# A change to a kernel

A Trainium2 kernel in raw Bass. Each change is traced through the code before it is run; then its result is given, and at the end why.

## The inputs

From the reference program:

~~~python
D_MODEL = 2048
BATCH = 1
SEQ = 256
DEPTH = 1
N_HEADS = 16
N_KV_HEADS = 4
HEAD_DIM = 128
Q_PER_KV = N_HEADS // N_KV_HEADS
Q_BLOCK = 128
ROPE_THETA = 10000.0
GRID_W = 64
ATTN_Q_DIM = N_HEADS * HEAD_DIM
ATTN_KV_DIM = N_KV_HEADS * HEAD_DIM
N_FOURIER_GROUPS = 4
FOURIER_GROUP_DIM = 256
FOURIER_DIM = N_FOURIER_GROUPS * FOURIER_GROUP_DIM
IN_PROJ_DIM = ATTN_Q_DIM + 2 * ATTN_KV_DIM + FOURIER_DIM + 2 * D_MODEL
N_GROUPS = 4
EXPERTS_PER_GROUP = 8
N_EXPERTS = N_GROUPS * EXPERTS_PER_GROUP
TOP_K_IN_GROUP = 2
EXPERT_FF = 512
NORM_EPS = 1e-6
kernel_name = "hybrid_gqa_fnet_hmoe_block"
_drawn_inputs = setup_inputs
def setup_inputs(seed: int = 0) -> dict:
    key = jax.random.key(seed)
    ks = jax.random.split(key, 24)
    f32 = jnp.float32
    def w(k, shape, fan_in, mult=1.0):
        return jax.random.normal(k, shape, f32) * (mult * fan_in ** -0.5)
    def gain(k, shape):
        return 1.0 + 0.05 * jax.random.normal(k, shape, f32)
    return {
        "x": jax.random.normal(ks[0], (BATCH, SEQ, D_MODEL), f32),
        "c": jax.random.normal(ks[1], (BATCH, D_MODEL), f32),
        "w_ada": w(ks[2], (D_MODEL, 6 * D_MODEL), D_MODEL, 0.5),
        "b_ada": 0.02 * jax.random.normal(ks[3], (6 * D_MODEL,), f32),
        "g_pre_mix": gain(ks[4], (D_MODEL,)),
        "g_post_mix": gain(ks[5], (D_MODEL,)),
        "w_in": w(ks[6], (D_MODEL, IN_PROJ_DIM), D_MODEL),
        "q_norm_g": gain(ks[7], (HEAD_DIM,)),
        "k_norm_g": gain(ks[8], (HEAD_DIM,)),
        "w_attn_out": w(ks[9], (ATTN_Q_DIM, D_MODEL), ATTN_Q_DIM),
        "w_fourier_out": w(ks[10], (FOURIER_DIM, D_MODEL), FOURIER_DIM),
        "w_mix_out": w(ks[11], (D_MODEL, D_MODEL), D_MODEL),
        "g_pre_ffn": gain(ks[12], (D_MODEL,)),
        "g_post_ffn": gain(ks[13], (D_MODEL,)),
        "w_group_router": w(ks[14], (D_MODEL, N_GROUPS), D_MODEL),
        "b_group_router": 0.01 * jax.random.normal(ks[15], (N_GROUPS,), f32),
        "w_expert_router": w(ks[16], (D_MODEL, N_EXPERTS), D_MODEL),
        "b_expert_router": 0.01 * jax.random.normal(ks[17], (N_EXPERTS,), f32),
        "w_exp_gate": w(ks[18], (N_EXPERTS, D_MODEL, EXPERT_FF), D_MODEL),
        "w_exp_up": w(ks[19], (N_EXPERTS, D_MODEL, EXPERT_FF), D_MODEL),
        "w_exp_down": w(ks[20], (N_EXPERTS, EXPERT_FF, D_MODEL), EXPERT_FF),
    }
def setup_inputs(seed=0):
    import zlib
    import numpy as np
    out = dict(_drawn_inputs(seed))
    spreads = {}
    factors = {'q_norm_g': 2.812,
     'k_norm_g': 3.137,
     'g_post_ffn': 3.921,
     'b_group_router': 8.0,
     'b_expert_router': 5.041}
    for name, (base, spread) in spreads.items():
        noise = np.random.default_rng([zlib.crc32(name.encode()), seed]).standard_normal(out[name].shape)
        drawn = base * np.exp(spread * noise) if base else spread * noise
        out[name] = __import__('jax').numpy.asarray(drawn.astype(out[name].dtype))
    for name, factor in factors.items():
        out[name] = (out[name] * factor).astype(out[name].dtype)
    return out
~~~

## The kernel

This version passes the check below. Parts that the changes do not touch are left out, as marked.

~~~python
from contextlib import ExitStack
import concourse.bass as bass
from concourse import mybir
# ... lines 4 to 9 stand in the diff
D = 2048
SEQ = 256
TT = SEQ // P
KD = D // P
CW = 512
ND = D // CW
HD = 128
NH = 16
NKV = 4
HPC = CW // HD
FD = 1024
FG = 256
KF = FD // P
Q_CHUNKS = NH * HD // CW
# ... lines 24 to 35 left out
EPS = 1e-6
SCALE = float(HD) ** -0.5
FAR = 1e37
# ... lines 39 to 44 stand in the diff
class Order:
    def __init__(self, eng, sem, base=0):
        self.eng, self.sem, self.base, self.n = eng, sem, base, 0
# ... lines 48 to 51 left out
def build(nc, x, c, w_ada, b_ada, g_pre_mix, g_post_mix, w_in, q_norm_g, k_norm_g, w_attn_out, w_fourier_out,
          w_mix_out, g_pre_ffn, g_post_ffn, w_group_router, b_group_router, w_expert_router, b_expert_router,
          w_exp_gate, w_exp_up, w_exp_down, k_cos, k_sin, k_dft_tok, k_dft_ch, k_ident, k_upper, k_row, out):
    mods_dram = nc.dram_tensor("mods_scratch", (N_ADA, CW), F32, kind="Internal").ap()
    with ExitStack() as ctx:
        def sb(name, n, dt=F32):
# ... lines 58 to 69 stand in the diff
        ident = sb("ident", P)
        ones = sb("ones", SEQ)
        ones_row = ones[0:1, :]
        cos_t = sb("cos_t", TT * HD)
        sin_t = sb("sin_t", TT * HD)
        small = sb("small", 160)
        meta = sb("meta", 16, I32)
# ... lines 77 to 83 stand in the diff
        v_sb = r_kvf[:, 1024:2048].rearrange("p (t d) -> p t d", t=TT)
        f_sb = r_kvf[:, 2048:4096].rearrange("p (t d) -> p t d", t=TT)
        fT = r_kvf[:, 2048:4096].rearrange("p (k s) -> p k s", k=KF)
        g_pre = r_kvf[:, 0:D]
        h2T = r_kvf[:, :].rearrange("p (k s) -> p k s", k=KD)
        gate3 = gate[:, :].rearrange("p (t d) -> p t d", t=TT)
        a_row = gate[:, 0:CW]
        accs = [acc[:, j * CW:(j + 1) * CW] for j in range(2)]
# ... lines 92 to 96 left out
        ring3 = [r[:, :].rearrange("p (k n) -> p k n", k=HK) for r in ring]
# ... lines 98 to 104 left out
        cosg = [ring[5][:, 2048 + 256 * a:2304 + 256 * a].rearrange("p (t n) -> p t n", t=TT) for a in range(2)]
        sing = [ring[5][:, 2560 + 256 * a:2816 + 256 * a].rearrange("p (t n) -> p t n", t=TT) for a in range(2)]
        g_qk = ring[5][:, 3072:3072 + 2 * HD].rearrange("p (a n) -> p a n", a=2)
        probs = [ring[5][:, 2048 + 512 * b:2560 + 512 * b].rearrange("p (t s) -> p t s", t=TT) for b in range(2)]
# ... lines 109 to 115 stand in the diff
        cs = small[:, 0:KD]
        s_col = small[:, 16:32]
        ss = small[:, 32:40]
# ... lines 119 to 129 left out
        ao_v = w_attn_out.rearrange("(k p) n -> p k n", p=P)
        fo_v = w_fourier_out.rearrange("(k p) n -> p k n", p=P)
        mo_v = w_mix_out.rearrange("(k p) n -> p k n", p=P)
        x_v = x.rearrange("b (t p) d -> p (b t) d", p=P)
# ... lines 134 to 146 left out
        ga_ready = sem("ga_ready")
# ... lines 148 to 150 left out
        ada_sum_ready = sem("ada_sum_ready")
        ada_reduced = sem("ada_reduced")
        ada_row_out = sem("ada_row_out")
        row_stored = [sem(f"row_stored{s}") for s in range(2)]
# ... lines 155 to 159 left out
        tr_done = sem("tr_done")
        tr_out = sem("tr_out")
        slot_ready = [sem(f"slot_ready{s}") for s in range(RING)]
# ... lines 163 to 168 stand in the diff
        exp_done = sem("exp_done")
        probs_ready = sem("probs_ready")
        pt_done = sem("pt_done")
        pt_ready = sem("pt_ready")
        pv_done = sem("pv_done")
        attn_ready = sem("attn_ready")
# ... lines 175 to 178 left out
        mixed_ready = sem("mixed_ready")
# ... lines 180 to 216 left out
        acc_sumsq = sem("acc_sumsq")
# ... lines 218 to 220 left out
        halves = []
        owner = []
        pair_of, use_of = [], []
        def chunk(src, n, count, pair):
            for k in range(count):
                halves.append((src, k * HK, n))
                owner.append((len(pair_of), k == count - 1))
            use_of.append(pair_of.count(pair))
            pair_of.append(pair)
# ... lines 230 to 255 stand in the diff
                return ada_sum_ready, j + 1
            return ada_free[s], j + 1 - (2 * ND if s == ADA_SLOTS - 2 else 0)
        def ada_col(j):
            return (j % 2) * D + (j // 2) * CW if j < 2 * ND else j * CW
# ... lines 260 to 265 left out
        M_H, M_Q, M_MIX, M_H2 = 0, 2 * ND, 2 * ND + 2 * (Q_CHUNKS + 1), 4 * ND + 2 * (Q_CHUNKS + 1)
# ... lines 267 to 272 left out
                    body(i)
            return n_blk
        @block.sync
# ... lines 276 to 283 stand in the diff
            sp.dma_start(x3, x_v).then_inc(x_ready, 16)
            sp.dma_start(cs, c.rearrange("b (k p) -> p (b k)", p=P), allow_slow_non_contiguous=True).then_inc(c_ready, 16)
            sp.dma_start(ident[:, :], k_ident).then_inc(mod_consts, 16)
            sp.dma_start(b_all[0:N_ADA, :], b_ada.rearrange("(j n) -> j n", n=CW)).then_inc(mod_consts, 16)
            sp.dma_start(g_pre, bc_row(g_pre_mix)).then_inc(mod_consts, 16)
# ... lines 289 to 294 left out
            sp.dma_start(cos3, k_cos.rearrange("(t p) d -> p t d", p=P)).then_inc(rope_consts, 16)
            sp.dma_start(sin3, k_sin.rearrange("(t p) d -> p t d", p=P)).then_inc(rope_consts, 16)
            sp.dma_start(g_qk[:, 0, :], bc_row(q_norm_g)).then_inc(rope_consts, 16)
# ... lines 298 to 315 stand in the diff
                        sp.wait_ge(down_done, 2 * i + s - MIX_SLOTS - 1)
                    if s < MIX_SLOTS:
                        src = (w_exp_gate, w_exp_up)[s % 2]
                        half = s // 2
                        sp.dma_start(ring3[s], src[e, half * HK * P:(half + 1) * HK * P, :]
                                     .rearrange("(k p) n -> p k n", p=P)).then_inc(slot_ready[s], 16)
                    else:
                        n = s - MIX_SLOTS
                        for g in range(2):
                            sp.dma_start(ring3[s][:, g * KFF:(g + 1) * KFF, :],
                                         w_exp_down[e, :, (2 * g + n) * CW:(2 * g + n + 1) * CW]
                                         .rearrange("(k p) n -> p k n", p=P)).then_inc(slot_ready[s], 16)
# ... lines 328 to 330 left out
            sp.wait_ge(meta_ready, 1)
# ... lines 332 to 338 left out
        def _(pool):
# ... lines 340 to 345 left out
            for s in range(2):
                pool.wait_ge(row_stored[s], 16 * (N_ADA - 2 * ND) // 2)
# ... lines 348 to 355 left out
            pool.wait_ge(mixed_ready, 2 * ND)
# ... lines 357 to 360 left out
            pool.dma_start(upper, k_upper).then_inc(route_consts, 16)
            pool.dma_start(krow, bc_row(k_row)).then_inc(route_consts, 16)
            pool.wait_ge(h2_ready, 2)
# ... lines 364 to 370 stand in the diff
            o[0] += n
            return r_kvf[:, o[0] - n:o[0]]
        xg_flat = take(KD * SLOTS)
        xg = xg_flat.rearrange("p (k s) -> p k s", k=KD)
# ... lines 375 to 420 left out
        def _(pe):
            def gemm_steps(g, lhsT):
                pair, use = pair_of[g], use_of[g]
                mine = [r for r in range(N_HALVES) if owner[r][0] == g]
                if use:
                    pe.wait_ge(mm_out[pair], 2 * use)
                for hh, r in enumerate(mine):
                    slot = r % MIX_SLOTS
                    pe.wait_ge(slot_ready[slot], 16 * (r // MIX_SLOTS + 1))
                    for k in range(HK):
                        kk = hh * HK + k
                        end = kk == len(mine) * HK - 1
# ... lines 433 to 435 left out
                        if end:
                            last.then_inc(mm_done, 1)
                        elif k == HK - 1:
                            last.then_inc(slot_free[slot], 1)
                        yield
# ... lines 441 to 450 stand in the diff
            def reduce_row(j):
# ... lines 452 to 458 stand in the diff
                b = bank[4 + j % 2]
                cc = ada_col(j) // CW
# ... lines 461 to 466 stand in the diff
            first = [gemm_steps(G_IN[a], hT) for a in range(2)]
            for n in range(ND):
                for a in range(2):
                    if n:
                        if a == 0:
                            pe.wait_ge(tr_out, M_H + 2 * n)
# ... lines 473 to 478 left out
                    cc = ada_col(j) // CW
# ... lines 480 to 482 left out
                    for k in range(ADA_K):
                        kk = (ADA_SLOTS - 1) * ADA_K + k
# ... lines 485 to 503 left out
            for pair in range(2):
                pe.wait_ge(mm_out[pair], 8)
            pe.wait_ge(dft_ready, 32)
            for i in range(KF):
                if i >= 4:
                    pe.wait_ge(ab_ready[i % 2], (i - 4) // 2 + 1)
                for t in range(TT):
# ... lines 511 to 516 stand in the diff
                    pe.wait_ge(ab_ready[a], i // 2 + 1)
                if i < 4:
# ... lines 519 to 527 left out
            pe.wait_ge(tr_out, M_MIX)
            for a in range(2):
                pe.wait_ge(fT_ready[a], KF // 2)
# ... lines 531 to 546 left out
            def pv(h):
                pe.wait_ge(pt_ready, h + 1)
                if h >= 2:
                    pe.wait_ge(attn_ready, h - 1)
                for s in range(TT):
                    last = pe.matmul(bank[6 + h % 2][:, 0:SEQ], v_sb[:, s, (h // 4) * HD:(h // 4 + 1) * HD], pT[h % 2][:, s, :],
# ... lines 553 to 559 stand in the diff
            def fill(count):
                for _ in range(count):
                    next(gates, None)
            scores(0)
            for h in range(NH):
                if h + 1 < NH:
# ... lines 566 to 595 stand in the diff
                        for g in range(2):
                            last = pe.matmul(bank[2 + n][g * SLOTS:(g + 1) * SLOTS, :], p_mat[:, t, :],
                                             h2[:, t, (2 * g + n) * CW:(2 * g + n + 1) * CW], start=(t == 0), stop=(t == TT - 1),
# ... lines 599 to 605 left out
            pe.wait_ge(ada_row_out, N_ADA - 2 * ND)
# ... lines 607 to 626 left out
            pe.matmul(bank[5][:, 2 * NE:3 * NE], ones[:, 0:P], member[:, 1, :], start=False, stop=True).then_inc(ranks_done, 1)
# ... lines 628 to 630 left out
            pe.transpose(bank[4][0:NCAND, 128:256], flags, ident[:, :]).then_inc(flagsT_done, 1)
            pe.wait_ge(flagsT_ready, 1)
            pe.matmul(bank[4][:, 256:256 + NCAND], flagsT[0:NCAND, :], upper[0:NCAND, 0:NCAND], start=True, stop=True)\
              .then_inc(prefix_done, 1)
            def expert_block(i):
# ... lines 636 to 642 stand in the diff
                            last = pe.matmul(bank[0][a * SLOTS:(a + 1) * SLOTS, :], xg[:, kk, :], ring3[2 * half + a][:, k, :],
                                             start=(kk == 0), stop=(kk == KD - 1), skip_group_check=True)
                            if kk == HK - 1:
                                last.then_inc(slot_free[a], 1)
# ... lines 647 to 687 left out
        def _(act):
# ... lines 689 to 691 left out
            for t in range(TT):
                act.activation(h_tok[:, t, :], x3[:, t, :], ACT.Square, accum_out=ss[:, t:t + 1]).then_inc(sumsq_ready, 1)
            def root(dst, src, count, signal):
                act.activation(dst, src, ACT.Sqrt, bias=eps, scale=1.0 / count).then_inc(signal, 1)
# ... lines 696 to 698 left out
            def tr_copy(m, dst):
                act.wait_ge(tr_done, m + 1)
                act.activation(dst, bank[6 + m % 2][:, :].rearrange("p (b s) -> p b s", b=4), ACT.Copy).then_inc(tr_out, 1)
            def store_row(j):
                act.wait_ge(ada_reduced, j + 1)
# ... lines 704 to 709 stand in the diff
            for g in range(8):
                act.wait_ge(mm_done, g + 1)
                pair = pair_of[g]
                for t in range(TT):
                    src = bank[2 * pair + t][:, :]
                    if g <= Q_CHUNKS:
                        if g:
                            act.wait_ge(rope_done, 2 * (g - 1) + t + 1)
                        for hh in range(HPC):
                            act.activation(rope_junk[:, hh * HD:(hh + 1) * HD], src[:, hh * HD:(hh + 1) * HD], ACT.Square,
                                           accum_out=rms_q[:, t * HPC + hh:t * HPC + hh + 1])
                        dst = raw[:, t, :]
                    else:
                        dst = v_sb[:, t, :] if g == Q_CHUNKS + 1 else f_sb[:, t, (g - Q_CHUNKS - 2) * CW:(g - Q_CHUNKS - 1) * CW]
                    act.activation(dst, src, ACT.Copy).then_inc(mm_out[pair], 1)
                    if g <= Q_CHUNKS:
                        act.wait_ge(mm_out[pair], out_count(g, t))
# ... lines 727 to 730 left out
                if 1 <= g <= Q_CHUNKS + 1:
                    for t in range(TT):
                        dst = qT[:, 4 * (g - 1):4 * g, t * P:(t + 1) * P] if g <= Q_CHUNKS else kT[:, :, t * P:(t + 1) * P]
                        tr_copy(M_Q + 2 * (g - 1) + t, dst)
            def attn_copy(h):
                act.wait_ge(pv_done, h + 1)
                act.activation(qT[:, h, :], bank[6 + h % 2][:, 0:SEQ], ACT.Copy).then_inc(attn_ready, 1)
# ... lines 738 to 743 stand in the diff
            def gate_copy(n):
                act.wait_ge(mm_done, G_GA[n] + 1)
                for t in range(TT):
                    act.activation(ga_sb[:, t, n * CW:(n + 1) * CW], bank[4 + t][:, :], ACT.Copy).then_inc(mm_out[2], 1)
            for h in range(NH):
# ... lines 749 to 753 left out
                for t in range(TT):
                    b = 2 * (h % 2) + t
                    act.activation(probs[h % 2][:, t, :], bank[h % 2][:, t * SEQ:(t + 1) * SEQ], ACT.Exp,
# ... lines 757 to 788 stand in the diff
                    y = y1[:, t, n * CW:(n + 1) * CW]
                    act.activation(y, b, ACT.Copy).then_inc(mm_out[n % 2], 1)
                    act.wait_ge(mm_out[n % 2], out_count(G_MO[n], t))
                    act.activation(bank[6 + t][:, :], y, ACT.Square, accum_out=ss[:, t * ND + n:t * ND + n + 1]).then_inc(y1_ready, 1)
            act.wait_ge(y1_ready, 2 * ND)
            for t in range(TT):
                act.activation(junk4[:, t * ND:(t + 1) * ND], ss[:, t * ND:(t + 1) * ND], ACT.Copy, accum_out=rs[:, t:t + 1]).then_inc(y1_sum, 1)
            act.wait_ge(y1_sum, TT)
            root(rstd[:, 0:TT], rs[:, 0:TT], D, root_y)
            for t in range(TT):
                act.wait_ge(x1_ready, t + 1)
                act.activation(y1[:, t, :], x3[:, t, :], ACT.Square, accum_out=rs[:, t:t + 1]).then_inc(x1_sumsq, 1)
# ... lines 801 to 815 left out
            def gather_t_copy(v):
                for n in range(2):
                    act.wait_ge(gathered, 2 * v + n + 1)
                    act.activation(xg4[:, :, 4 * n:4 * n + 4, :], bank[6 + n][:, :].rearrange("p (k g s) -> p g k s", g=2, s=SLOTS),
                                   ACT.Copy).then_inc(xg_ready, 1)
            def expert_block(i):
                gather_copy(i + 1)
                act.wait_ge(st_done, i + 1)
                act.activation(s_mat, bank[4][:, 0:SEQ], ACT.Copy).then_inc(s_ready, 1)
# ... lines 825 to 828 left out
                for n in range(2):
                    act.wait_ge(down_done, 2 * i + n + 1)
                    act.activation(y_sb[:, n, :], bank[2 + n][:, :], ACT.Copy).then_inc(y_ready, 1)
# ... lines 832 to 834 left out
                expert_block(i)
            n_blk = further_blocks(act, expert_block)
# ... lines 837 to 843 stand in the diff
                act.wait_ge(out_ready, t + 1)
                act.dma_start(out_v[:, t, :], x3[:, t, :]).then_inc(out_stored, 16)
            act.wait_ge(out_stored, 32)
        @block.vector
        def _(dve):
            order = Order(dve, o_dve)
# ... lines 850 to 856 stand in the diff
                elif j >= 2:
                    dve.wait_ge(ada_reduced, j - 1)
                slots = ADA_SLOTS - 1 if j < 2 * ND else ADA_SLOTS
                for s in range(slots):
                    dve.wait_ge(*((ada_ready[s], 16 * (j + 1)) if j < 2 * ND else (ada_late[s], 16 * (j + 1 - 2 * ND))))
                    for k in range(ADA_K):
                        kk = s * ADA_K + k
                        if kk == 0:
                            ins = dve.tensor_scalar(a, ada3[s][:, k, :], s_col[:, kk:kk + 1], None, ALU.mult)
                        else:
                            ins = dve.scalar_tensor_tensor(a, ada3[s][:, k, :], s_col[:, kk:kk + 1], a, ALU.mult, ALU.add)
                        if k < ADA_K - 1:
                            order(ins)
                        elif s < slots - 1:
# ... lines 871 to 876 stand in the diff
                order(dve.tensor_scalar(h_tok[:, t, :], x3[:, t, :], rstd[:, t:t + 1], None, ALU.mult))
            dve.wait_ge(silu_c_ready, 1)
            dve.wait_ge(mod_consts, 48)
            for n in range(ND):
                ada_chunk(2 * n)
                ada_chunk(2 * n + 1)
                cols = slice(n * CW, (n + 1) * CW)
                dve.wait_ge(ada_reduced, 2 * n + 2)
                order(dve.scalar_tensor_tensor(a_row, bank[5][:, :], 1.0, g_pre[:, cols], ALU.add, ALU.mult))
                for t in range(TT):
                    order(dve.tensor_tensor(h_tok[:, t, cols], h_tok[:, t, cols], a_row, ALU.mult))
                    dve.tensor_tensor(h_tok[:, t, cols], h_tok[:, t, cols], bank[4][:, :], ALU.add).then_inc(h_ready, 1)
# ... lines 889 to 897 left out
            def rope(g, t):
# ... lines 899 to 918 left out
                dve.tensor_tensor(qr[:, t, :], qr[:, t, :], rope_tmp, ALU.add).then_inc(rope_done, 1)
            for g in range(8):
                for j in IN_ROWS.get(g, []):
                    ada_chunk(j)
# ... lines 923 to 928 stand in the diff
                if h >= 2:
                    dve.wait_ge(exp_done, 2 * (h - 1))
                order(dve.tensor_reduce(mx[:, b:b + 2], bank[h % 2][:, :].rearrange("p (t s) -> p t s", t=TT), AX_X, ALU.max))
                dve.tensor_scalar(nmx[:, b:b + 2], mx[:, b:b + 2], -SCALE, None, ALU.mult).then_inc(nmx_ready, 1)
# ... lines 933 to 944 left out
            for i in range(1, KF, 2):
                dve.wait_ge(f1_done, i + 1)
                dve.tensor_copy(ab[:, i, :], bank[i % 4][:, :]).then_inc(ab_ready[1], 1)
# ... lines 948 to 953 stand in the diff
                    row_max(h + 1)
# ... lines 955 to 987 stand in the diff
                dve.scalar_tensor_tensor(x3[:, t, :], y1[:, t, :], rstd[:, t:t + 1], x3[:, t, :], ALU.mult, ALU.add)\
                   .then_inc(x1_ready, 1)
            dve.wait_ge(x1_ready, TT)
            dve.wait_ge(rows_b, 16)
            dve.wait_ge(mm_done, G_MO[-1] + 1)
            for t in range(TT):
# ... lines 994 to 996 left out
                dve.tensor_tensor(h2[:, t, :], h2[:, t, :], rows[1], ALU.add).then_inc(h2_ready, 1)
# ... lines 998 to 1004 left out
            dve.tensor_copy(logitsT[0:NR, :], bank[4][0:NR, 0:SEQ]).then_inc(logitsT_ready, 1)
# ... lines 1006 to 1069 left out
            def expert_block(i):
# ... lines 1071 to 1083 left out
                for n in range(2):
                    for t in range(TT):
                        dve.wait_ge(scat_done, 4 * i + 2 * n + t + 1)
                        for g in range(2):
                            cols = slice((2 * g + n) * CW, (2 * g + n + 1) * CW)
# ... lines 1089 to 1145 left out
~~~

## The check

Each version is built for the chip and then run in the instruction-level simulator with its race detector on. The run must end, and the outputs must be finite and agree with the reference within bounds. A version can fail by a data race, a semaphore race, a deadlock, NaN or inf, wrong values, a read of memory that it has not written, or a refusal by the build. The simulator fills memory that was never written with NaN and refuses most reads of bytes that still belong to an earlier tile.

## Change 1, to the kernel above

~~~diff
--- before.py
+++ after.py
@@ -4,6 +4,7 @@
 ALU = mybir.AluOpType
 ACT = mybir.ActivationFunctionType
 F32 = mybir.dt.float32
+F32R = mybir.dt.float32r
 I32 = mybir.dt.int32
 AX_X = mybir.AxisListType.X
 P = 128
@@ -39,6 +40,9 @@
 MIX_SLOTS = 4
 RING = 6
 HK = 8
+GK = 2
+W_BUFS = HK // GK
+GPH = HK // GK
 ADA_SLOTS = 4
 ADA_K = KD // ADA_SLOTS
 N_ADA = 6 * ND
@@ -58,12 +62,19 @@
             return ctx.enter_context(nc.sbuf_tensor(name, [P, n], dt))
         def sem(name):
             return ctx.enter_context(nc.semaphore(name))
-        ring = [sb(f"ring{s}", HK * CW) for s in range(RING)]
+        def sb_twin(name, n):
+            with nc.sbuf_tensor(name, [P, n], F32) as plain:
+                pass
+            return plain, ctx.enter_context(nc.sbuf_tensor(name + "_parts", [P, n], F32R))
+        ring = [sb(f"ring{s}", HK * CW) for s in range(2)]
+        ring2, w_hi_all = sb_twin("ring2", HK * CW)
+        ring3_, w_lo_all = sb_twin("ring3", HK * CW)
+        ring += [ring2, ring3_] + [sb(f"ring{s}", HK * CW) for s in range(4, RING)]
         ada_w = sb("ada_w", ADA_SLOTS * ADA_K * CW)
-        x_sb = sb("x_sb", TT * D)
-        r_h = sb("r_h", KD * SEQ)
-        r_q = sb("r_q", KD * SEQ)
-        r_kvf = sb("r_kvf", KD * SEQ)
+        x_sb, x_parts = sb_twin("x_sb", TT * D)
+        r_h, h_parts = sb_twin("r_h", KD * SEQ)
+        r_q, q_parts = sb_twin("r_q", KD * SEQ)
+        r_kvf, kvf_parts = sb_twin("r_kvf", KD * SEQ)
         gate = sb("gate", TT * CW)
         acc = sb("acc", 2 * CW)
         b_all = sb("b_all", CW)
@@ -77,7 +88,7 @@
         bank = [ctx.enter_context(nc.psum_tensor(f"bank{b}", [P, CW], F32)) for b in range(8)]
         x3 = x_sb[:, :].rearrange("p (t d) -> p t d", t=TT)
         hT = r_h[:, :].rearrange("p (k s) -> p k s", k=KD)
-        y1 = r_h[:, :].rearrange("p (t d) -> p t d", t=TT)
+        y1 = r_q[:, :].rearrange("p (t d) -> p t d", t=TT)
         h_tok = r_q[:, :].rearrange("p (t d) -> p t d", t=TT)
         qT = r_q[:, :].rearrange("p (h s) -> p h s", h=NH)
         kT = r_kvf[:, 0:NKV * SEQ].rearrange("p (h s) -> p h s", h=NKV)
@@ -109,7 +120,14 @@
         pT = [ring[5][:, 3072 + 512 * b:3584 + 512 * b].rearrange("p (s q) -> p s q", s=TT) for b in range(2)]
         ga_sb = ring[4][:, :].rearrange("p (t d) -> p t d", t=TT)
         mixed = ring[5][:, :].rearrange("p (t d) -> p t d", t=TT)
-        mT = qT
+        def parts(t, k):
+            return t.rearrange("p (k s) -> p k s", k=k)
+        hT_hi, hT_lo = parts(x_parts[:, :], KD), parts(h_parts[:, :], KD)
+        fT_hi, fT_lo = parts(kvf_parts[:, 0:2048], KF), parts(kvf_parts[:, 2048:4096], KF)
+        aT_hi, aT_lo = parts(x_parts[:, :], KD), parts(q_parts[:, :], KD)
+        mT_hi, mT_lo = parts(h_parts[:, :], KD), parts(kvf_parts[:, :], KD)
+        w_hi = [w_hi_all[:, b * GK * CW:(b + 1) * GK * CW].rearrange("p (k n) -> p k n", k=GK) for b in range(W_BUFS)]
+        w_lo = [w_lo_all[:, b * GK * CW:(b + 1) * GK * CW].rearrange("p (k n) -> p k n", k=GK) for b in range(W_BUFS)]
         wr = gate[:, 0:KD * NR].rearrange("p (k n) -> p k n", k=KD)
         upper = gate[:, 576:704]
         krow = gate[:, 704:704 + k_row.shape[0]]
@@ -163,6 +181,13 @@
         slot_free = [sem(f"slot_free{s}") for s in range(RING)]
         mm_done = sem("mm_done")
         mm_out = [sem(f"mm_out{s}") for s in range(3)]
+        hi_ready = sem("hi_ready")
+        lo_ready = sem("lo_ready")
+        gran_done = sem("gran_done")
+        hT_hi_ready, fT_hi_ready, aT_hi_ready = sem("hT_hi_ready"), sem("fT_hi_ready"), sem("aT_hi_ready")
+        hT_lo_ready, fT_lo_ready, aT_lo_ready = sem("hT_lo_ready"), sem("fT_lo_ready"), sem("aT_lo_ready")
+        mT_lo_ready = sem("mT_lo_ready")
+        x_again = sem("x_again")
         rope_done = sem("rope_done")
         score_done = sem("score_done")
         nmx_ready = sem("nmx_ready")
@@ -230,26 +255,40 @@
             return len(pair_of) - 1
         G_IN = [chunk(w_in_v, n, 2, n % 2) for n in range(8)]
         G_GA = [chunk(w_in_v, 8 + n, 2, 2) for n in range(ND)]
-        G_AO = [chunk(ao_v, n, 2, n % 2) for n in range(ND)]
+        N_PLAIN = len(halves)
         G_GF, G_FO = [], []
         for n in range(ND):
             G_GF.append(chunk(w_in_v, 12 + n, 2, 0))
             G_FO.append(chunk(fo_v, n, 1, 1))
+        G_AO = [chunk(ao_v, n, 2, n % 2) for n in range(ND)]
         G_MO = [chunk(mo_v, n, 2, n % 2) for n in range(ND)]
         N_HALVES = len(halves)
-        assert N_HALVES % MIX_SLOTS == 0
-        MIX_USES = N_HALVES // MIX_SLOTS
+        N_GRAN = (N_HALVES - N_PLAIN) * GPH
+        PLAIN_USES = N_PLAIN // MIX_SLOTS
+        MIX_USES = [PLAIN_USES + (N_HALVES - N_PLAIN) // 2] * 2 + [PLAIN_USES] * 2
+        assert N_PLAIN % MIX_SLOTS == 0 and (N_HALVES - N_PLAIN) % 2 == 0
+        def gran_range(g):
+            mine = [r for r in range(N_HALVES) if owner[r][0] == g]
+            return (mine[0] - N_PLAIN) * GPH, (mine[-1] + 1 - N_PLAIN) * GPH
+        def ends_chunk(q):
+            return q % GPH == GPH - 1 and owner[N_PLAIN + q // GPH][1]
+        def gran_used(q):
+            if ends_chunk(q):
+                return mm_done, owner[N_PLAIN + q // GPH][0] + 1
+            return gran_done, sum(1 for v in range(q + 1) if not ends_chunk(v))
         def out_count(g, t):
             return 2 * use_of[g] + t + 1
         def frees(s, upto):
-            return sum(1 for r in range(s, upto + 1, MIX_SLOTS) if not owner[r][1])
+            return sum(1 for r in range(s, min(upto, N_PLAIN - 1) + 1, MIX_SLOTS) if not owner[r][1])
         def half_used(r):
             g, last = owner[r]
             return (mm_done, g + 1) if last else (slot_free[r % MIX_SLOTS], frees(r % MIX_SLOTS, r))
         IN_ROWS = {g: [2 * ND + g - 2] for g in range(2, 8)}
-        AO_ROWS = {n: [2 * ND + 6 + n] for n in range(ND)}
-        FO_ROWS = {0: [18, 19], 1: [20, 21], 2: [22], 3: [23]}
         N_IN_ROWS = len(IN_ROWS)
+        FOURIER_ROW = 2 * ND + N_IN_ROWS
+        HEAD_ROWS = {5: 15, 9: 16, 13: 17, NH: 18}
+        FO_ROWS = {0: [], 1: [19], 2: [20], 3: [21]}
+        AO_ROWS = {0: [22], 1: [23], 2: [], 3: []}
         def ada_slot_used(j, s):
             early = j < 2 * ND
             if s == (ADA_SLOTS - 2 if early else ADA_SLOTS - 1):
@@ -276,8 +315,11 @@
         def _(sp):
             def half_load(r):
                 src, k0, n = halves[r]
-                s = r % MIX_SLOTS
-                if r >= MIX_SLOTS:
+                u = r - N_PLAIN
+                s = r % MIX_SLOTS if u < 0 else u % 2
+                if u >= 2:
+                    sp.wait_ge(lo_ready, GPH * (u - 1))
+                elif r >= MIX_SLOTS:
                     sp.wait_ge(*half_used(r - MIX_SLOTS))
                 sp.dma_start(ring3[s], src[:, k0:k0 + HK, n * CW:(n + 1) * CW]).then_inc(slot_ready[s], 16)
             early_half = {1: 0, 2: 2, 4: 1, 5: 3}
@@ -298,18 +340,23 @@
             sp.dma_start(g_qk[:, 1, :], bc_row(k_norm_g)).then_inc(rope_consts, 16)
             for r in [MIX_SLOTS + 1] + list(range(MIX_SLOTS + 3, N_HALVES)):
                 half_load(r)
+                if r == N_PLAIN + gran_range(G_MO[0])[0] // GPH + 2:
+                    sp.wait_ge(mm_done, G_AO[-1] + 1)
+                    sp.dma_start(x3, x_v).then_inc(x_again, 16)
                 if r == 2 * MIX_SLOTS:
                     sp.dma_start(dft_tok, k_dft_tok.rearrange("(t p) n -> p t n", p=P)).then_inc(dft_ready, 16)
                     sp.dma_start(dft_ch, k_dft_ch.rearrange("(t p) n -> p t n", p=P)).then_inc(dft_ready, 16)
             def expert_load(e, i):
-                for s in range(RING):
+                for s in range(RING) if i is not None else (0, 1, 4, 5, 2, 3):
                     if i is None:
-                        if s < MIX_SLOTS:
-                            sp.wait_ge(*half_used(N_HALVES - MIX_SLOTS + s))
+                        if s < 2:
+                            sp.wait_ge(lo_ready, N_GRAN - GPH * (1 - s))
+                        elif s < MIX_SLOTS:
+                            sp.wait_ge(mm_done, G_MO[-1] + 1)
                         elif s == MIX_SLOTS:
                             sp.wait_ge(tr_done, M_H2)
                     elif s < 2:
-                        sp.wait_ge(slot_free[s], i + frees(s, N_HALVES - 1))
+                        sp.wait_ge(slot_free[s], i + frees(s, N_PLAIN - 1))
                     elif s < MIX_SLOTS:
                         sp.wait_ge(gu_done, i)
                     else:
@@ -364,7 +411,7 @@
             pool.dma_start(rows[2], bc_row(mod_row(5))).then_inc(rows_c, 16)
             pool.dma_start(rows[3], bc_row(g_post_ffn)).then_inc(rows_c, 16)
         acc_out = y1
-        h2 = h_tok
+        h2 = r_h[:, :].rearrange("p (t d) -> p t d", t=TT)
         gained = [ring[t][:, 0:D] for t in range(TT)]
         o = [0]
         def take(n):
@@ -441,10 +488,33 @@
             def gemm(g, lhsT):
                 for _ in gemm_steps(g, lhsT):
                     pass
+            def split_steps(g, hi, lo):
+                pair, use = pair_of[g], use_of[g]
+                first, after = gran_range(g)
+                pe.wait_ge(mm_out[pair], 2 * use)
+                for q in range(first, after):
+                    pe.wait_ge(lo_ready, q + 1)
+                    wh, wl = w_hi[q % W_BUFS], w_lo[q % W_BUFS]
+                    for k in range(GK):
+                        kk = (q - first) * GK + k
+                        end = q == after - 1 and k == GK - 1
+                        for t in range(TT):
+                            cols = slice(t * P, (t + 1) * P)
+                            b = bank[2 * pair + t][:, :]
+                            pe.matmul(b, hi[:, kk, cols], wh[:, k, :], start=(kk == 0), stop=False)
+                            pe.matmul(b, hi[:, kk, cols], wl[:, k, :], start=False, stop=False)
+                            last = pe.matmul(b, lo[:, kk, cols], wh[:, k, :], start=False, stop=end)
+                    last.then_inc(mm_done if end else gran_done, 1)
+                    yield
+            def split_gemm(g, hi, lo):
+                for _ in split_steps(g, hi, lo):
+                    pass
             def transposes(m, src, ready, value):
                 pe.wait_ge(ready, value)
                 if m >= 2:
                     pe.wait_ge(tr_out, m - 1)
+                if M_MIX + 2 <= m < M_H2 + 2:
+                    pe.wait_ge(mT_lo_ready, m - M_MIX - 1)
                 for b in range(4):
                     last = pe.transpose(bank[6 + m % 2][:, b * P:(b + 1) * P], src[:, b * P:(b + 1) * P], ident[:, :])
                 last.then_inc(tr_done, 1)
@@ -452,7 +522,7 @@
                 pe.wait_ge(ada_sum_ready, j + 1)
                 if j < 2 * ND + 2:
                     pe.wait_ge(h_ready, 2 * ND)
-                elif j - 2 * ND - N_IN_ROWS in (0, 1):
+                elif j in (19, 20):
                     pe.wait_ge(mm_out[2], 2 * ND)
                 else:
                     pe.wait_ge(ada_row_out, j - 2 * ND - 1)
@@ -461,6 +531,15 @@
                 pe.matmul(b[0:1, :], ones[:, 0:1], accs[j % 2], start=True, stop=False)
                 pe.matmul(b[0:1, :], ident[0:N_ADA, cc:cc + 1], b_all[0:N_ADA, :], start=False, stop=True)\
                   .then_inc(ada_reduced, 1)
+            def reduce_row_halves(j):
+                pe.wait_ge(ada_sum_ready, j + 1)
+                pe.wait_ge(ada_row_out, j - 2 * ND)
+                cc = ada_col(j) // CW
+                for b in range(2):
+                    dst, cols = bank[6 + b][0:1, SEQ:2 * SEQ], slice(b * SEQ, (b + 1) * SEQ)
+                    pe.matmul(dst, ones[:, 0:1], accs[j % 2][:, cols], start=True, stop=False)
+                    last = pe.matmul(dst, ident[0:N_ADA, cc:cc + 1], b_all[0:N_ADA, cols], start=False, stop=True)
+                last.then_inc(ada_reduced, 1)
             pe.wait_ge(ones_ready, 1)
             pe.wait_ge(mod_consts, 48)
             pe.wait_ge(silu_c_ready, 1)
@@ -511,6 +590,7 @@
                     last = pe.matmul(bank[i % 4][:, :], f_sb[:, t, i * P:(i + 1) * P], dft_tok[:, t, :],
                                      start=(t == 0), stop=(t == TT - 1))
                 last.then_inc(f1_done, 1)
+            reduce_row(FOURIER_ROW)
             for i in range(KF):
                 grp, cc = i // 2, i % 2
                 for a in range(2):
@@ -553,7 +633,7 @@
                                      start=(s == 0), stop=(s == TT - 1))
                 last.then_inc(pv_done, 1)
             def gate_steps():
-                pe.wait_ge(ada_row_out, N_IN_ROWS)
+                pe.wait_ge(ada_row_out, N_IN_ROWS + 1)
                 for g in G_GA:
                     yield from gemm_steps(g, hT)
             gates = gate_steps()
@@ -566,30 +646,51 @@
                     scores(h + 1)
                 fill(2)
                 probs_t(h)
+                if h in HEAD_ROWS:
+                    pe.wait_ge(attn_ready, h - 1)
+                    reduce_row_halves(HEAD_ROWS[h])
                 fill(1)
+                if h in HEAD_ROWS:
+                    pe.wait_ge(ada_row_out, HEAD_ROWS[h] - 2 * ND + 1)
                 if h >= 1:
                     pv(h - 1)
                 fill(1)
             pv(NH - 1)
             fill(1)
             pe.wait_ge(attn_ready, NH)
+            reduce_row_halves(HEAD_ROWS[NH])
             for n in range(ND):
-                gemm(G_AO[n], qT)
+                steps = split_steps(G_GF[n], hT_hi, hT_lo)
+                for k in range(0, KD, GK):
+                    if n == 0 and k % 4 == 0:
+                        pe.wait_ge(hT_lo_ready, k // 4 + 1)
+                    next(steps)
+                for _ in steps:
+                    pass
+                if n == 0:
+                    pe.wait_ge(fT_lo_ready, 1)
+                split_gemm(G_FO[n], fT_hi, fT_lo)
+                for j in FO_ROWS[n]:
+                    reduce_row(j)
+            pe.wait_ge(aT_lo_ready, 2)
+            for n in range(ND):
+                split_gemm(G_AO[n], aT_hi, aT_lo)
                 for j in AO_ROWS[n]:
-                    reduce_row(j)
-            for n in range(ND):
-                gemm(G_GF[n], hT)
-                gemm(G_FO[n], fT)
-                for j in FO_ROWS[n]:
                     reduce_row(j)
                 if n:
                     for t in range(TT):
                         transposes(M_MIX + 2 * (n - 1) + t, mixed[:, t, (n - 1) * CW:n * CW], mixed_ready, 2 * (n - 1) + t + 1)
+            steps = split_steps(G_MO[0], mT_hi, mT_lo)
+            pe.wait_ge(mT_lo_ready, 2 * (ND - 1))
+            for _ in range((ND - 1) * CW // P // GK):
+                next(steps)
             for t in range(TT):
                 transposes(M_MIX + 2 * (ND - 1) + t, mixed[:, t, (ND - 1) * CW:D], mixed_ready, 2 * (ND - 1) + t + 1)
-            pe.wait_ge(tr_out, M_H2)
-            for g in G_MO:
-                gemm(g, mT)
+            pe.wait_ge(mT_lo_ready, 2 * ND)
+            for _ in steps:
+                pass
+            for g in G_MO[1:]:
+                split_gemm(g, mT_hi, mT_lo)
             def gather():
                 for n in range(2):
                     for t in range(TT):
@@ -636,7 +737,7 @@
                 pe.wait_ge(xg_ready, 2 * i + 2)
                 for half in range(2):
                     for a in range(2):
-                        pe.wait_ge(slot_ready[2 * half + a], 16 * (i + 1 + MIX_USES))
+                        pe.wait_ge(slot_ready[2 * half + a], 16 * (i + 1 + MIX_USES[2 * half + a]))
                     for k in range(HK):
                         kk = half * HK + k
                         for a in range(2):
@@ -704,6 +805,13 @@
                 act.activation(accs[j % 2][0:1, :], bank[4 + j % 2][0:1, :], ACT.Copy).then_inc(ada_row_out, 1)
                 act.wait_ge(ada_row_out, j - 2 * ND + 1)
                 act.dma_start(mods_dram[j:j + 1, :], accs[j % 2][0:1, :]).then_inc(row_stored[j % 2], 16)
+            def store_row_halves(j):
+                act.wait_ge(ada_reduced, j + 1)
+                for b in range(2):
+                    last = act.activation(accs[j % 2][0:1, b * SEQ:(b + 1) * SEQ], bank[6 + b][0:1, SEQ:2 * SEQ], ACT.Copy)
+                last.then_inc(ada_row_out, 1)
+                act.wait_ge(ada_row_out, j - 2 * ND + 1)
+                act.dma_start(mods_dram[j:j + 1, :], accs[j % 2][0:1, :]).then_inc(row_stored[j % 2], 16)
             for n in range(ND):
                 for t in range(TT):
                     tr_copy(M_H + 2 * n + t, hT[:, 4 * n:4 * n + 4, t * P:(t + 1) * P])
@@ -738,6 +846,7 @@
             for i in range(0, KF, 2):
                 act.wait_ge(f1_done, i + 1)
                 act.activation(ab[:, i, :], bank[i % 4][:, :], ACT.Copy).then_inc(ab_ready[0], 1)
+            store_row(FOURIER_ROW)
             for i in range(0, KF, 2):
                 act.wait_ge(f2_done, i + 1)
                 act.activation(fT[:, i, :], bank[i % 4][:, 0:SEQ], ACT.Copy).then_inc(fT_ready[0], 1)
@@ -757,32 +866,61 @@
                                    bias=nmx[:, b:b + 1], scale=SCALE, accum_out=rs[:, b:b + 1]).then_inc(exp_done, 1)
                 if h >= 2:
                     attn_copy(h - 2)
+                if h in HEAD_ROWS:
+                    store_row_halves(HEAD_ROWS[h])
+                if h in (7, 8, 10, 11):
+                    p = (7, 8, 10, 11).index(h)
+                    act.activation(hT_hi[:, 4 * p:4 * p + 4, :], hT[:, 4 * p:4 * p + 4, :], ACT.Copy).then_inc(hT_hi_ready, 1)
             attn_copy(NH - 2)
             attn_copy(NH - 1)
             gate_copy(ND - 1)
+            splits = [0]
+            def split_upto(q):
+                while splits[0] < min(q, N_GRAN):
+                    v = splits[0]
+                    u, k = v // GPH, v % GPH * GK
+                    if v % GPH == 0:
+                        act.wait_ge(slot_ready[u % 2], 16 * (PLAIN_USES + u // 2 + 1))
+                    if v >= W_BUFS:
+                        act.wait_ge(*gran_used(v - W_BUFS))
+                    act.activation(w_hi[v % W_BUFS], ring3[u % 2][:, k:k + GK, :], ACT.Copy).then_inc(hi_ready, 1)
+                    splits[0] += 1
+            ahead = W_BUFS - 1
+            split_upto(W_BUFS)
+            act.activation(fT_hi, fT, ACT.Copy).then_inc(fT_hi_ready, 1)
+            store_row_halves(HEAD_ROWS[NH])
             act.wait_ge(mm_out[2], 2 * ND)
             for n in range(ND):
                 for t in range(TT):
                     v = ga_sb[:, t, n * CW:(n + 1) * CW]
                     act.activation(v, v, ACT.Sigmoid).then_inc(ga_ready, 1)
             for n in range(ND):
+                split_upto(gran_range(G_GF[n])[1] + ahead)
+                act.wait_ge(mm_done, G_GF[n] + 1)
+                for t in range(TT):
+                    if n:
+                        act.wait_ge(mm_out[1], out_count(G_FO[n - 1], t))
+                    act.activation(gate3[:, t, :], bank[t][:, :], ACT.Sigmoid).then_inc(mm_out[0], 1)
+                if n == ND - 1:
+                    for p in range(2):
+                        act.activation(aT_hi[:, 8 * p:8 * p + 8, :], qT[:, 8 * p:8 * p + 8, :], ACT.Copy).then_inc(aT_hi_ready, 1)
+                split_upto(gran_range(G_FO[n])[1] + ahead)
+                for j in FO_ROWS[n]:
+                    store_row(j)
+            def mixed_copy(n):
+                for t in range(TT):
+                    tr_copy(M_MIX + 2 * n + t, mT_hi[:, 4 * n:4 * n + 4, t * P:(t + 1) * P])
+            for n in range(ND):
+                split_upto(gran_range(G_AO[n])[1] + ahead)
                 for j in AO_ROWS[n]:
                     store_row(j)
-            for n in range(ND):
-                act.wait_ge(mm_done, G_GF[n] + 1)
-                for t in range(TT):
-                    if n:
-                        act.wait_ge(mixed_ready, 2 * (n - 1) + t + 1)
-                    act.activation(gate3[:, t, :], bank[t][:, :], ACT.Sigmoid).then_inc(mm_out[0], 1)
-                for j in FO_ROWS[n]:
-                    store_row(j)
                 if n:
-                    for t in range(TT):
-                        tr_copy(M_MIX + 2 * (n - 1) + t, mT[:, 4 * (n - 1):4 * n, t * P:(t + 1) * P])
-            for t in range(TT):
-                tr_copy(M_MIX + 2 * (ND - 1) + t, mT[:, 4 * (ND - 1):4 * ND, t * P:(t + 1) * P])
+                    mixed_copy(n - 1)
+            split_upto(gran_range(G_MO[0])[1])
+            mixed_copy(ND - 1)
             root(junk4[:, 0:1], eps, 1, table_ready)
             for n in range(ND):
+                split_upto(gran_range(G_MO[n])[1] + ahead)
                 act.wait_ge(mm_done, G_MO[n] + 1)
                 for t in range(TT):
                     b = bank[2 * (n % 2) + t][:, :]
@@ -837,7 +975,7 @@
             root(junk4[:, 2:3], eps, 1, table_ready)
             for t in range(TT):
                 act.wait_ge(scat_out[t], 2 * n_blk + 1)
-                act.activation(r_q[:, t * D:(t + 1) * D], acc_out[:, t, :], ACT.Square, accum_out=ss[:, t:t + 1]).then_inc(acc_sumsq, 1)
+                act.activation(r_h[:, t * D:(t + 1) * D], acc_out[:, t, :], ACT.Square, accum_out=ss[:, t:t + 1]).then_inc(acc_sumsq, 1)
                 act.wait_ge(acc_sumsq, t + 1)
                 root(rstd[:, t:t + 1], ss[:, t:t + 1], D, root_out)
             for t in range(TT):
@@ -850,7 +988,7 @@
             def signal(ins, s, value):
                 ins.then_inc(s, 1)
                 dve.wait_ge(s, value)
-            def ada_chunk(j):
+            def ada_steps(j):
                 a = accs[j % 2]
                 if j >= 2 * ND + 2:
                     dve.wait_ge(row_stored[j % 2], 16 * ((j - 2 * ND) // 2))
@@ -871,6 +1009,11 @@
                             signal(ins, *ada_slot_used(j, s))
                         else:
                             ins.then_inc(ada_sum_ready, 1)
+                        if k % 2:
+                            yield
+            def ada_chunk(j):
+                for _ in ada_steps(j):
+                    pass
             dve.wait_ge(root_x, 1)
             order(dve.reciprocal(rstd[:, 0:TT], rstd[:, 0:TT]))
             for t in range(TT):
@@ -923,6 +1066,7 @@
                 if g <= Q_CHUNKS:
                     for t in range(TT):
                         rope(g, t)
+            ada_chunk(FOURIER_ROW)
             def row_max(h):
                 b = 2 * (h % 2)
                 dve.wait_ge(score_done, h + 1)
@@ -948,6 +1092,10 @@
             for i in range(1, KF, 2):
                 dve.wait_ge(f2_done, i + 1)
                 dve.tensor_copy(fT[:, i, :], bank[i % 4][:, 0:SEQ]).then_inc(fT_ready[1], 1)
+            def all_rows():
+                for j in range(FOURIER_ROW + 1, N_ADA):
+                    yield from ada_steps(j)
+            rows_left = all_rows()
             row_max(0)
             for h in range(NH):
                 if h + 1 < NH:
@@ -955,33 +1103,74 @@
                 normalise(h)
                 if h >= 1:
                     pt_copy(h - 1)
+                for _ in range(2):
+                    next(rows_left)
             pt_copy(NH - 1)
+            splits = [0]
+            def split_upto(q):
+                while splits[0] < min(q, N_GRAN):
+                    v = splits[0]
+                    u, k = v // GPH, v % GPH * GK
+                    dve.wait_ge(hi_ready, v + 1)
+                    dve.tensor_tensor(w_lo[v % W_BUFS], ring3[u % 2][:, k:k + GK, :], w_hi[v % W_BUFS].bitcast(F32), ALU.subtract)\
+                       .then_inc(lo_ready, 1)
+                    splits[0] += 1
+                    if v % 3 < 2:
+                        next(rows_left, None)
+            ahead = W_BUFS - 1
+            dve.wait_ge(mm_done, G_GA[-1] + 1)
+            for p in range(4):
+                dve.wait_ge(hT_hi_ready, p + 1)
+                dve.tensor_tensor(hT_lo[:, 4 * p:4 * p + 4, :], hT[:, 4 * p:4 * p + 4, :], hT_hi[:, 4 * p:4 * p + 4, :].bitcast(F32),
+                                  ALU.subtract).then_inc(hT_lo_ready, 1)
+                split_upto(p + 1)
+            dve.wait_ge(fT_hi_ready, 1)
+            dve.tensor_tensor(fT_lo, fT, fT_hi.bitcast(F32), ALU.subtract).then_inc(fT_lo_ready, 1)
             for n in range(ND):
-                for j in AO_ROWS[n]:
-                    ada_chunk(j)
-                g, cols = G_AO[n], slice(n * CW, (n + 1) * CW)
-                dve.wait_ge(mm_done, g + 1)
-                dve.wait_ge(ga_ready, 2 * n + 2)
-                for t in range(TT):
-                    dve.tensor_tensor(mixed[:, t, cols], ga_sb[:, t, cols], bank[2 * pair_of[g] + t][:, :], ALU.mult)\
-                       .then_inc(mm_out[pair_of[g]], 1)
-            for n in range(ND):
-                for j in FO_ROWS[n]:
-                    ada_chunk(j)
+                if n == ND - 1:
+                    split_upto(gran_range(G_GF[n])[1] + ahead)
+                    for p in range(2):
+                        dve.wait_ge(aT_hi_ready, p + 1)
+                        dve.tensor_tensor(aT_lo[:, 8 * p:8 * p + 8, :], qT[:, 8 * p:8 * p + 8, :],
+                                          aT_hi[:, 8 * p:8 * p + 8, :].bitcast(F32), ALU.subtract).then_inc(aT_lo_ready, 1)
+                split_upto(gran_range(G_FO[n])[1] + ahead)
                 g, cols = G_FO[n], slice(n * CW, (n + 1) * CW)
                 dve.wait_ge(mm_done, g + 1)
                 for t in range(TT):
                     dve.wait_ge(mm_out[0], out_count(G_GF[n], t))
-                    signal(dve.tensor_tensor(gate3[:, t, :], gate3[:, t, :], bank[2 + t][:, :], ALU.mult), mm_out[1], out_count(g, t))
-                    dve.tensor_tensor(mixed[:, t, cols], mixed[:, t, cols], gate3[:, t, :], ALU.add).then_inc(mixed_ready, 1)
+                    dve.tensor_tensor(mixed[:, t, cols], gate3[:, t, :], bank[2 + t][:, :], ALU.mult).then_inc(mm_out[1], 1)
+            def mixed_low(n):
+                for t in range(TT):
+                    m = M_MIX + 2 * n + t
+                    hi = mT_hi[:, 4 * n:4 * n + 4, t * P:(t + 1) * P]
+                    dve.wait_ge(tr_out, m + 1)
+                    dve.tensor_tensor(mT_lo[:, 4 * n:4 * n + 4, t * P:(t + 1) * P],
+                                      bank[6 + m % 2][:, :].rearrange("p (b s) -> p b s", b=4), hi.bitcast(F32), ALU.subtract)\
+                       .then_inc(mT_lo_ready, 1)
+            dve.wait_ge(ga_ready, 2 * ND)
+            for n in range(ND):
+                g, cols = G_AO[n], slice(n * CW, (n + 1) * CW)
+                split_upto(gran_range(g)[1] + ahead)
+                dve.wait_ge(mm_done, g + 1)
+                for t in range(TT):
+                    signal(dve.tensor_tensor(ga_sb[:, t, cols], ga_sb[:, t, cols], bank[2 * pair_of[g] + t][:, :], ALU.mult),
+                           mm_out[pair_of[g]], out_count(g, t))
+                    dve.tensor_tensor(mixed[:, t, cols], mixed[:, t, cols], ga_sb[:, t, cols], ALU.add).then_inc(mixed_ready, 1)
+                if n:
+                    mixed_low(n - 1)
+            split_upto(gran_range(G_MO[0])[1])
+            mixed_low(ND - 1)
+            split_upto(gran_range(G_MO[0])[1] + ahead)
             dve.wait_ge(rows_a, 64)
             signal(dve.tensor_tensor(rows[0], rows[0], rows[1], ALU.mult), gg1_ready, 1)
             order(dve.scalar_tensor_tensor(rows[2], rows[2], 1.0, rows[3], ALU.add, ALU.mult))
             for n in range(ND):
                 cols = slice(n * CW, (n + 1) * CW)
+                split_upto(gran_range(G_MO[n])[1] + ahead)
                 for t in range(TT):
                     dve.wait_ge(y1_ready, 2 * n + t + 1)
                     order(dve.tensor_tensor(y1[:, t, cols], y1[:, t, cols], rows[0][:, cols], ALU.mult))
+            dve.wait_ge(x_again, 16)
             dve.wait_ge(root_y, 1)
             order(dve.reciprocal(rstd[:, 0:TT], rstd[:, 0:TT]))
             for t in range(TT):
~~~

### Trace

1. Hunks in order.
 - F32R and the granule constants: GK=2, W_BUFS=4, GPH=4.
 - `sb_twin` gives F32R views over ring2, ring3, x_sb, r_h, r_q and r_kvf.
 - `y1` moves to r_q; new parts views; new semaphores.
 - Chunk order becomes IN, GA, (GF, FO)x4, AO, MO; row tables change.
 - SP: ring loads use two slots, x is reloaded, expert load order changes. Then `h2` moves to r_h.
 - PE: split gemms, `reduce_row_halves` on banks 6 and 7, row 14 after the first Fourier stage, MIX_USES per slot.
 - ACT: hi copies, row stores, r_h as final junk.
 - DVE: `ada_steps` generator, low parts, `mixed` written by FO first and then added to by AO.

2. Space and twins. Each twin closes the first tensor and at once opens one of the same shape, so the total does not grow. The design needs the second to take the first's address, which immediate reuse of the freed range gives. The hi views are read by DVE through `.bitcast(F32)`. Every matmul part is produced by an ACT or DVE write of dtype F32R, and both operands are F32R. Destinations stay F32 banks. The VectorE subtraction has at most one PSUM input.

3. Counts. Plain halves: 8*2+4*2=24, so PLAIN_USES=6. The rest: 4*3+8+8=28, giving N_GRAN=112. MIX_USES is [20,20,6,6]; slots 0 and 1 get 6+14=20 loads. Granules: GF0 0..7, FO0 8..11, GF1 12..19, FO3 44..47, AO0 48..55, AO3 72..79, MO0 80..87, MO3 104..111.

4. Can a slot be overwritten early? u=0 is r=24, slot 0, waiting on `half_used(20)`; u=1 waits on 21. For u=2 the wait is `lo_ready` 4, which is granules 0..3 of u=0. DVE's low part follows ACT's `hi_ready`, so both readers are done. Buffer reuse: ACT waits `gran_used(v - W_BUFS)` and DVE inherits that through `hi_ready`. The first four granules land in ring2 and ring3, whose GA weights are finished, as `gate_copy(ND - 1)` waits mm_done of the last gate chunk.

5. Overlays.
 - hT_hi goes over x at heads 7, 8, 10, 11, after h_tok was made.
 - hT_lo is in place over hT, after `mm_done, G_GA[-1] + 1`.
 - fT_hi covers kT and v; ACT has passed `pv_done` 16. fT_lo is in place with identical indices.
 - aT_hi overwrites hT_hi after ACT waits mm_done of GF3.
 - mT_hi takes r_h and mT_lo takes r_kvf after AO1's transposes, hence after GF3 and FO3; matmuls complete in program order.
 - y1 in r_q is written after MO0, past AO's reads of aT_lo.
 - x is reloaded after AO3 and DVE waits `x_again`.
 - h2 in r_h waits `G_MO[-1] + 1`.

6. Rows during attention. A late row has 16 operations and a yield every second one: 8 yields. Two per head means row 15 ends at h=3, 16 at h=7, 17 at h=11, 18 at h=15; the reductions are at 5, 9, 13 and the end. Row 17 starts at h=8 and waits row_stored[1] for 64: rows 9, 11, 13, 15, with 15 stored at ACT's h=5. Row 18 starts at h=12 and needs 80, ending with row 16, stored at h=9. No cycle.

7. Banks 6 and 7. Does `start=True` on columns 256..511 hit an open PV group? At h=5 PE waits `attn_ready` 4, so pv(3) has been copied, and pv(4) is not issued until `ada_row_out` reaches 8, when row 15 has been copied out. No group is open and no ACT read overlaps. For row 18, all 16 heads are copied; row 21's wait `ada_row_out` 12 covers it before the mixed transposes.

8. Row 14. PE reduces it after the f1 loop into bank 4, having waited `ada_row_out` 5 (rows 8..12). DVE computes the sum before its `ab` copies, and ACT stores it after its own. `gate_steps` waits 7, protecting banks 4 and 5.

9. Rows 19..23 are a deadlock candidate: `next(rows_left)` may block DVE within a granule sequence. A step is taken when v%3<2, so row 19 starts at v=0 and ends at 10; row 20 is 12..22, row 21 24..34, row 22 36..46, row 23 48..58. At v=12 row 18 must be stored, and ACT does it before the sigmoids with only granules 0..3 needed. At v=24 row 19 must be stored: PE reduces it after granule 23, whose low part exists, and ACT first makes granules up to 26, needing granule 22 used. At v=36, row 20 follows granule 35 in the same way. At v=48 row 21 follows granule 47, and ACT needs only up to 50, so 46 used. FO3's wait on mm_out[1] asks for FO2 consumed, done in DVE's n=2 trip. Row 23 ends at 58, inside `split_upto(59)`, before the reduction after AO1. Every cycle opens.

10. Mixed tail. PE's transposes of block 0 come after AO1; ACT copies them, then DVE's `mixed_low(0)` waits tr_out. Before MO0 PE needs mT_lo_ready 6, supplied by `mixed_low(2)`. It then runs 6 granules, 80..85. ACT's `split_upto(88)` needs granule 83, available. The last two transposes and `mT_lo_ready` 8 precede granules 86 and 87. Bank reuse is closed by `pe.wait_ge(mT_lo_ready, m - M_MIX - 1)`; for m=M_MIX+2 it is 1. ACT and DVE read one bank in turn through tr_out.

11. SP order: r=46 is u=22, loaded before the wait for AO3, whose granules end in u=19. No hold-up. In MO, ACT's n=1 split comes after y1_ready of n=0, which DVE awaits first; consistent.

12. mm_out: pair 0 is consumed by ACT (GF), DVE (AO), ACT (MO), and pair 1 by DVE, DVE, ACT, two per chunk, matching `out_count`. gate3 is rewritten only after `mm_out[1], out_count(G_FO[n - 1], t)`. The `mixed` read in AO3 follows FO3's write through AO1's wait for mm_out[1]. `mixed_ready` still reaches 8.

13. Experts: slot 0 waits lo_ready 108, slot 1 112, ring4/5 tr_done M_H2, slots 2 and 3 the last mm_done. The later `frees(s, N_PLAIN - 1)` matches. The final junk in r_h follows the last scatter. Other r_h uses and the gate-copy trip lie in omitted lines.

14. Values: hi*hi + hi*lo + lo*hi leaves out only lo*lo, which is small. The riskiest access is DVE blocking on a row store in the granule loop, closed by the ahead-by-three bound in `split_upto`; the second is the twin addresses. No fault was found, and a pass is the forecast.

Verdict before the run: it passes the check (chance of passing: 83 in 100).

### Result

The version passed the check.

## Why change 1 passed

A near version failed with a data race:

~~~text
PsumBankConflict: PSUM bank conflict (core 0): PE WRITE(bank7) and the earlier Activation READ(bank7) both use PSUM bank 7, partitions 0-31, and nothing orders them: the earlier instruction is Activation instruction #128 and engine PE is only synchronized with Activation instructions through #127.
Prior Instruction I-3615 : ACT Activation wait:S[pv_done]>=4 out=[dt.float32@r_q_set+768:[[4096, 128], [1, 256]]] in=[dt.float32@bank7_set:[[512, 128], [1, 256]], 0, 1, 0] func=ActivationFunctionType.Copy  update:S[attn_ready]++1
[cut]
~~~

From that version to this one:

~~~diff
--- before.py
+++ after.py
@@ -647,12 +647,16 @@
                 fill(2)
                 probs_t(h)
+                if h in HEAD_ROWS:
+                    pe.wait_ge(attn_ready, h - 1)
+                    reduce_row_halves(HEAD_ROWS[h])
                 fill(1)
+                if h in HEAD_ROWS:
+                    pe.wait_ge(ada_row_out, HEAD_ROWS[h] - 2 * ND + 1)
                 if h >= 1:
                     pv(h - 1)
-                if h in HEAD_ROWS:
-                    reduce_row_halves(HEAD_ROWS[h])
                 fill(1)
             pv(NH - 1)
             fill(1)
+            pe.wait_ge(attn_ready, NH)
             reduce_row_halves(HEAD_ROWS[NH])
             for n in range(ND):
~~~

The likeliest place to break is the row reduction added inside attention. `reduce_row_halves` writes columns 256..511 of partition 0 in banks 6 and 7, while `attn_copy` reads columns 0..255 of the same banks. The deciding rule is in the message and in the Trainium skill's PSUM page: two engines on one bank and 32-partition quadrant need an order, even at disjoint columns.

At h=5 the line `pe.wait_ge(attn_ready, h - 1)` waits for 4, so heads 0..3 are copied out and both banks are idle. Then `pe.wait_ge(ada_row_out, HEAD_ROWS[h] - 2 * ND + 1)` waits for 8, so ACT has read row 15 before pv(4) writes bank 6.

The near version reduced after `pv(h - 1)`. At h=5, pv(4) had waited only for `attn_ready` 3. The message's ACT instruction waits `pv_done` 4 and writes r_q+768, which is head 3 at 256 columns a head, from bank 7. Its increment is the fourth, which PE had not awaited, hence the conflict. The added `pe.wait_ge(attn_ready, NH)` guards row 18 in the same way; no printed run isolates it.

On a chip. No chip run of this version is shown, and a pass in the simulator leaves that open.

The trace in hindsight. Step 7 decided it: "At h=5 PE waits `attn_ready` 4", then pv(4) held until `ada_row_out` 8. Both recount correctly, and this is the pair the near version lacked. 

The counts of steps 3, 6 and 9 recompute: 112 granules, 8 yields a row, row 23 ending at v=58. Step 2 rested on a guess that a twin takes the first tensor's address; the pass makes that likely and settles that the build accepts the F32R operands. Steps 13's r_h uses and gate-copy trip rested on left-out lines. Step 14 ranked the granule-loop blocking and the twins as riskiest, whereas the near version broke at the banks of step 7.

To carry over. When a change puts a small matmul into spare columns of a PSUM bank that another engine reads, check that PE waits for the latest read of every bank it touches, and that the small result is read out before the next write to that bank.
